# A change to a kernel

A Trainium2 kernel in raw Bass. Each change is traced through the code before it is run; then its result is given, and at the end why.

## The inputs

From the reference program:

~~~python
D_MODEL = 1024
BATCH = 1
SEQ = 512
DEPTH = 1
RET_HEADS = 4
RET_QK_DIM = 128
RET_V_DIM = 256
RET_CHUNK = 128
RET_QK_WIDTH = RET_HEADS * RET_QK_DIM
RET_V_WIDTH = RET_HEADS * RET_V_DIM
ROPE_BASE = 10000.0
SGU_GROUPS = 4
SGU_GROUP_DIM = 256
SGU_CHUNK = 128
SGU_WIDTH = SGU_GROUPS * SGU_GROUP_DIM
IN_WIDTHS = (RET_QK_WIDTH, RET_QK_WIDTH, RET_V_WIDTH, RET_V_WIDTH, SGU_WIDTH, SGU_WIDTH, D_MODEL, D_MODEL)
IN_WIDTH = 7168
IN_SPLITS = (512, 1024, 2048, 3072, 4096, 5120, 6144)
PEER_HEADS = 8
PEER_N_KEYS = 128
PEER_N_EXPERTS = PEER_N_KEYS * PEER_N_KEYS
PEER_KEY_DIM = 256
PEER_HALF = PEER_KEY_DIM // 2
PEER_TOPK = 16
PEER_TOKEN_BLOCK = 128
N_MOD = 6
EPS = 1e-6
_first_inputs = first_inputs
_narrow_inputs = first_inputs
DEPTH_2 = 2
CTX_LEN = 256
GRID_W = 64
BLOCK = 128
WINDOW = 128
NEG_INF = -1e30
H_A = 8
HKV_A = 2
G_A = H_A // HKV_A
HD_A = 64
SCALE_A = HD_A ** -0.5
H_B = 8
Q_LORA = 384
KV_LORA = 256
NOPE_B = 64
ROPE_B = 32
V_B = 64
W_C = 512
def setup_inputs(seed=0):
    out = dict(first_inputs(seed))
    for name, value in second_inputs(seed + 1).items():
        if name != "x":
            out[name + "_2"] = value
    return out
def setup_inputs(seed=0):
    import zlib
    import numpy as np
    out = dict(_drawn_inputs(seed))
    spreads = {}
    factors = {'c_2': 2.751,
     'ctx_2': 42.282,
     'c_ctx_2': 41.87,
     'b_mod_2': 8.0,
     'g_pre_2': 8.0,
     'g_post_2': 8.0,
     'sink_2': 8.0,
     'g_qa_2': 64.0,
     'w_qb_2': 37.139,
     'g_kva_2': 64.0,
     'w_kvb_2': 36.604,
     'conv_w_2': 2.753}
    for name, (base, spread) in spreads.items():
        noise = np.random.default_rng([zlib.crc32(name.encode()), seed]).standard_normal(out[name].shape)
        drawn = base * np.exp(spread * noise) if base else spread * noise
        out[name] = jnp.asarray(drawn.astype(out[name].dtype))
    for name, factor in factors.items():
        out[name] = (out[name] * factor).astype(out[name].dtype)
    return out
~~~

## The kernel

This version passes the check below. Parts that the changes do not touch are left out, as marked.

~~~python
import numpy as np
import concourse.bass as bass
from concourse import mybir
from contextlib import ExitStack
P = 128
D = 1024
T = 512
C = 256
A = T + C
KD = D // P
TX, TA = T // P, A // P
EPS = 1e-6
# ... lines 13 to 17 left out
HA, HDA, HB, NOPE, ROPE, VB = 8, 64, 8, 64, 32, 64
QKB = NOPE + ROPE
QL, KVL = 3, 2
# ... lines 21 to 24 left out
RING = 8
# ... lines 26 to 37 left out
KPT, GES = 8, 8
# ... lines 39 to 82 left out
        self.jobs, self.by_key, self.ranks = [], {}, {"A": 0, "V": 0}
# ... lines 84 to 86 left out
    def chunk(self, key, what, split=True):
# ... lines 88 to 98 left out
    def job(self, key, owner, frees=(), bank=None):
        j = Job()
        j.key, j.owner, j.fill, j.rank = key, owner, len(self.jobs), self.ranks[owner]
        j.bank = j.fill % RING if bank is None else bank
        j.before = self.in_bank.get(j.bank)
        self.in_bank[j.bank] = j
        j.split = min(len(self.splits) - 1 + self.look, self.limit)
        self.ranks[owner] += 1
        self.jobs.append(j)
        assert key not in self.by_key
        self.by_key[key] = j
        for c in frees:
            self.free[self.chunk_at[c]] = j.fill + 1
    def summed(self, key):
        self.summing[self.chunk_at[key]] = len(self.summing) + 1
def units(kind, l):
    out = []
    for heads in ([(h, h + 4) for h in range(4)] if kind == "A" else [(h,) for h in range(HB)]):
        for qb in range(TX):
            lo, hi = (max(qb - 1, 0), min(qb + 2, TX)) if kind == "A" else (0, TX)
# ... lines 119 to 124 left out
def make_plan():
    p = Plan()
    def lin(key, what, owner, n, cols=("x",)):
# ... lines 128 to 131 left out
    def rows(key, what, owner, beside, means=False):
# ... lines 133 to 226 left out
    for l in range(LAYERS):
        upd = l < LAYERS - 1
# ... lines 229 to 272 left out
        def rows_out(kind, us, u):
            _, _, lo, hi = us[u]
# ... lines 275 to 295 left out
        def attend_b():
            us = units("B", l)
            n = len(us) // 2
            for i in range(n + 2):
# ... lines 300 to 305 left out
                if 1 <= i <= n:
                    for u in (2 * i - 2, 2 * i - 1):
                        rows_out("B", us, u)
                if i >= 2:
                    p.job(("Y", "B", l, i - 2), "V")
        def heads(h):
            if h == 0:
                project(0)
            if h + 1 < HB:
                project(h + 1)
            else:
                p.limit = np.inf
        def project(h):
            p.chunk(("hb", l, h), ("hb", l, h), False)
            p.job(("hq", l, h, "x"), "V", [] if upd or h % 2 == 0 else [("hb", l, h)])
# ... lines 321 to 328 stand in the diff
                p.job((("z", b, l), f, c), "A", [(("z", b, l), f)] if c == xc[-1] else [])
        def branch(b):
            for f in range(2, 4):
                z_gate(b, f)
            if b < 2:
                for f in range(4):
# ... lines 335 to 418 left out
class Counts:
    def __init__(self, eng, plan):
        self.eng, self.plan = eng, plan
# ... lines 422 to 425 left out
    def inc(self, sem):
        self.made[sem.name] = self.made.get(sem.name, 0) + 1
        self.last = sem
        return 1
    def own(self):
        return self.last, self.at(self.last, self.made[self.last.name])
    def next(self, sem, n=1):
        self.taken[sem.name] = self.taken.get(sem.name, 0) + n
        return self.at(sem, self.taken[sem.name])
    def filling(self, filled, key):
        return self.at(filled, self.plan.by_key[key].fill + 1)
    def reading(self, sem, key):
        return self.at(sem, self.plan.by_key[key].rank + 1)
# ... lines 439 to 442 left out
        return (v_used, self.plan.summing[c]) if c in self.plan.summing else (filled, self.plan.free[c])
def build(nc, plan, d, out):
# ... lines 445 to 453 left out
    with ctx:
        def sb(name, shape, dt=f32):
            return ctx.enter_context(nc.sbuf_tensor(name, shape, dt))
# ... lines 457 to 461 left out
        mod = sb("mod", [P, 96, 3])
        scl1 = sb("scl1", [P, KD])
        scl2 = sb("scl2", [P, KD])
        pre = sb("pre", [P, LAYERS, 2, KD])
        post = sb("post", [P, LAYERS, 2, KD])
        rt0 = -(-nc.sbuf_base // 32) * 32
# ... lines 468 to 473 stand in the diff
        mv = sb("mv", [P, TX, 2])
        rs = sb("rs", [P, TX])
        warm = sb("warm", [P, 5])
        POOL = 45568
        pool0 = -(-nc.sbuf_base // 32) * 32
        sb("pool", [P, POOL + 8])
        def place(name, at, *dims, dt=f32):
            assert at + int(np.prod(dims)) <= POOL, name
            return nc.alloc_sbuf_tensor_at(name, [P, *dims], dt, offset=pool0 + 4 * at)
        WR = place("WR", 0, SLOTS, KD, P)
        WH, WL = place("WH", 4096, SLOTS, KD, P, dt=f32r), place("WL", 8192, SLOTS, KD, P, dt=f32r)
        X0 = 12288
        bank = [ctx.enter_context(nc.psum_tensor(f"bank{b}", [P, 512], f32)) for b in range(RING)]
        def sem(name):
            return ctx.enter_context(nc.semaphore(name))
        filled = sem("filled")
        act_read, dve_read = sem("act_read"), sem("dve_read")
        act_step, dve_step = sem("act_step"), sem("dve_step")
# ... lines 492 to 525 left out
        kt_ready = sem("kt_ready")
        hot_keys, hot_a, hot_b, hot_last = sem("hot_keys"), sem("hot_a"), sem("hot_b"), sem("hot_last")
        a_ready = sem("a_ready")
        t_full, t_hi, t_split = sem("t_full"), sem("t_hi"), sem("t_split")
        x_kept, x_back = sem("x_kept"), sem("x_back")
        res_ready = sem("res_ready")
# ... lines 532 to 537 stand in the diff
        raw_loaded, raw2_loaded, cs_ready = sem("raw_loaded"), sem("raw2_loaded"), sem("cs_ready")
        cr_ready, ch_high, ch_ready = sem("cr_ready"), sem("ch_high"), sem("ch_ready")
        resc_ready, gated_c, first_back = sem("resc_ready"), sem("gated_c"), sem("first_back")
        sink_in, sink_ready = sem("sink_in"), sem("sink_ready")
        os_ready, os_summed = sem("os_ready"), sem("os_summed")
        part_squared, mean_ready, root_ready = sem("part_squared"), sem("mean_ready"), sem("root_ready")
        out_ready = sem("out_ready")
        block = ctx.enter_context(nc.Block())
        def V(name, k=0, n=1):
            return vec[:, VEC[name] + k:VEC[name] + k + n]
        def col(t, tt):
            return t[:, tt * P:(tt + 1) * P]
        XT = place("XT", X0, KD, T)
# ... lines 551 to 596 left out
        X1 = place("X1", X0 + 4096, KD, T)
        gw = place("gw", F0 + 11264, KD, QUAD)
        Hxh, Hxl = place("Hxh", X0, KD, T, dt=f32r), place("Hxl", X0 + 4096, KD, T, dt=f32r)
        Hch, Hcl = place("Hch", X0 + 8192, KD, C, dt=f32r), place("Hcl", X0 + 10240, KD, C, dt=f32r)
        H2 = {"x": (Hxh, Hxl), "c": (Hch, Hcl)}
        B0 = X0 + 12288
        X2 = place("X2", B0 + 14336, KD, A)
        X2W = place("X2W", B0, KD, A)
        XC0 = place("XC0", B0 + 6144, KD, C)
        Cr, Cs = place("Cr", B0 + 8192, KD, C), place("Cs", B0 + 10240, KD, C)
        R4 = place("R4", B0, 3, T)
        LAT, KR = place("LAT", B0 + 1536, QL + KVL, A), place("KR", B0 + 5376, 1, A)
        SrowB = place("SrowB", B0 + 6144, 3, A)
# ... lines 610 to 615 stand in the diff
        SrowA = place("SrowA", B0 + 5376, 3, A)
        PTA = [place("PTA0", B0, 2, TX + 1, P), place("PTA1", B0 + 7680, 2, TX + 1, P)]
        least, total, esA = (place(n_, B0 + 20736 + 48 * i_, TA, HA) for i_, n_ in enumerate(("least", "total", "esA")))
        firsts = place("firsts", B0 + 20880, 8)
        M4 = place("M4", B0 + 9216, KD, A)
        vA = place("vA", B0 + 15360, TA, P)
        vT = place("vT", B0 + 7680, 1, A)
        kc, vc = tab[:, 3328:3584], tab[:, 3584:3840]
        yT = place("yT", B0, 4, A)
        y2h, y2l = place("y2h", B0 + 3072, 4, A, dt=f32r), place("y2l", B0 + 6144, 4, A, dt=f32r)
        SG, SG2 = place("SG", B0 + 19200, 2, A), place("SG2", B0 + 6144, 2, A)
        C1, ZP = place("C1", B0 + 15360, 2, A), place("ZP", B0 + 16896, 2, A + 4)
# ... lines 628 to 631 left out
        OR, squared = place("OR", B0, TX, D), place("squared", B0 + 4096, 4, TX, 256)
        sumq, mean3 = place("sumq", B0 + 8192, 4, TX), place("mean3", B0 + 8208, TX)
        rootq = place("rootq", B0 + 8216, TX)
        XB = place("XB", B0 + 15360, TX, D)
# ... lines 636 to 638 left out
        Srow = {n_: [t_[:, r, :] for r in range(3)] + [tab[:, 2560:2560 + A]]
                for n_, t_ in (("A", SrowA), ("B", SrowB))}
        PT = {"A": PTA, "B": PTB}
        def lat_sq(j):
            return SrowB[:, j, :] if j < 3 else PTB[1][:, :, :, :].rearrange("p a b c -> p a (b c)")[:, j - 3, :]
        def spread_at(f):
# ... lines 645 to 650 stand in the diff
            return slice(0, T if c == "x" else C)
        def work_c(l):
            return XC0 if l == 0 else X2W[:, :, T:A]
        @block.sync
        def _(sp):
            k = Counts(sp, plan)
            def load(n):
                if n >= SLOTS:
                    if n - SLOTS in plan.split_of:
                        sp.wait_ge(w_split, plan.split_of[n - SLOTS] + 1)
                    elif n - SLOTS in plan.mod_of:
# ... lines 662 to 679 left out
            def store_gates(tt, q):
                tb = (tt * (P // 4) + q) // 4
                sp.wait_ge(act_read, k.reading(act_read, ("g", tt, q)))
# ... lines 683 to 721 left out
            for c in range(2, NK):
# ... lines 723 to 731 left out
                t, part = (c + 4) // KPT, (c + 4) % KPT
                if 2 <= t < NK // KPT and part < GATE_PARTS:
                    load_gates(t, part * NTB // GATE_PARTS, (part + 1) * NTB // GATE_PARTS)
            for n in range(v0 + NK, len(plan.chunks)):
                load(n)
                if n == plan.chunk_at[("vac", 1)] + SLOTS:
                    sp.wait_ge(act_read, k.reading(act_read, ("xrow", KD - 1)))
                    sp.dma_start(rows_dram[:, :, :], XR[:, :, :]).then_inc(x_kept, 16)
            for t in range(TX):
                for half in range(2):
                    sp.wait_ge(out_ready, 2 * t + half + 1)
                    cols = slice(half * D // 2, (half + 1) * D // 2)
                    sp.dma_start(out[:, t, cols], XB[:, t, cols]).then_inc(out_done, 16)
            sp.wait_ge(out_done, 16 * 2 * TX)
        @block.gpsimd
        def _(pool):
# ... lines 748 to 760 left out
            for b in range(NK):
                if hot_in(b):
                    tt, q = hot_in(b)
                    n = tt * (P // 4) + q
                    if q == 0:
                        pool.wait_ge(dve_read, k.reading(dve_read, ("kt", tt)))
# ... lines 767 to 784 left out
        def _(pe):
# ... lines 786 to 794 left out
            def three(a, b):
                return [(a[0], b[0]), (a[1], b[0]), (a[0], b[1])]
            def fill(key, calls):
                before = plan.by_key[key].before
                if before:
                    free = act_read if before.owner == "A" else dve_read
                    pe.wait_ge(free, k.reading(free, before.key))
# ... lines 802 to 805 left out
            def product(key, out_cols, pairs, rows=P, tiles=None, per=1):
                def calls(b):
                    for n, (a, r) in enumerate(pairs):
                        if tiles is not None and n % per == 0:
                            pe.wait_ge(tiles, k.next(tiles))
                        yield nc.tensor.matmul(b[0:rows, out_cols], a, r, start=n == 0, stop=n == len(pairs) - 1)
                fill(key, calls)
            def in_halves(key, chunk, src, cols):
                before = plan.by_key[key].before
                free = act_read if before.owner == "A" else dve_read
                pe.wait_ge(free, k.reading(free, before.key))
# ... lines 817 to 824 left out
            def linear(key, chunk, src, cols, rows=P, tiles=None):
                wh, wl = halves(chunk)
                pairs = []
# ... lines 828 to 830 left out
            def by_tile(parts, src):
                banks = []
                for key, chunk, cols in parts:
                    before = plan.by_key[key].before
                    if before:
                        free = act_read if before.owner == "A" else dve_read
                        pe.wait_ge(free, k.reading(free, before.key))
# ... lines 838 to 847 left out
            def two_chunks(parts, src, cols):
                banks = []
                for key, _ in parts:
                    before = plan.by_key[key].before
                    free = act_read if before.owner == "A" else dve_read
                    pe.wait_ge(free, k.reading(free, before.key))
# ... lines 854 to 864 left out
            def out_rows(l):
                for pair in range(4):
# ... lines 867 to 871 left out
                    for tiles in groups:
                        for t in range(TX):
                            job = plan.by_key[(("wo", l), pair, t)]
                            if tiles[0] == 0:
                                free = act_read if job.before.owner == "A" else dve_read
                                pe.wait_ge(free, k.reading(free, job.before.key))
# ... lines 878 to 890 left out
            def token_rows(key, means=None):
                for pair in range(4):
# ... lines 893 to 898 left out
                    for t in range(TX):
                        pairs = []
# ... lines 901 to 970 left out
            def means():
                pe.wait_ge(act_read, k.reading(act_read, ("y", RET_H - 1, 1)))
# ... lines 973 to 1009 left out
            for f in range(17):
# ... lines 1011 to 1026 left out
                if f:
                    pe.wait_ge(act_read, k.reading(act_read, ("pq", f - 1)))
# ... lines 1029 to 1057 left out
            for c in range(NK):
                wh, wl = halves(("V", c))
                pe.wait_ge(t_split, k.next(t_split))
                for dd in V_ORDER:
                    if c == 0:
                        old = sums[dd].before
                        free = act_read if old.owner == "A" else dve_read
                        pe.wait_ge(free, k.reading(free, old.key))
                    pairs = three((wh[:, dd, :], wl[:, dd, :]), (ah[:, c % 4, :], al[:, c % 4, :]))
# ... lines 1067 to 1074 left out
            def first_sums():
                q = T // QUADS
                both = [plan.by_key[key] for key in (("pre", 0, "x"), ("final",))]
                for job in both:
                    free = act_read if job.before.owner == "A" else dve_read
                    pe.wait_ge(free, k.reading(free, job.before.key))
# ... lines 1081 to 1095 left out
            for l in range(LAYERS):
# ... lines 1097 to 1136 left out
                def values_out():
                    pe.wait_ge(act_read, k.reading(act_read, ("va", l, xc[-1])))
# ... lines 1139 to 1155 left out
                def attend_a():
                    us = units("A", l)
                    n = len(us) // 2
                    for i in range(n + 2):
                        if i < n and us[2 * i][1] == 0:
                            pe.wait_ge(qk_ready, k.next(qk_ready, 1 if i else 2))
                        for u, part in scores_of(us, 2 * i, 2 * i + 1) if i < n else ():
                            h, qb, lo, hi = us[u]
                            p0 = HDA * (h // 4)
                            q, kk = col(qA[p0:p0 + HDA, h % 4, :], qb), kA[p0:p0 + HDA, 0, :]
                            far = kk[:, T:A] if upd else kc[p0:p0 + HDA, :]
                            keys = far if part else kk[:, lo * P:hi * P]
# ... lines 1168 to 1177 left out
                        if i >= 2:
                            j = i - 2
                            lo, hi = us[2 * j][2:]
                            tiles = list(range(lo, hi)) + [TX, TX + 1]
                            pe.wait_ge(act_read, k.reading(act_read, ("T", "A", l, 2 * j + 1, 1 if len(tiles) > 4 else 0)
# ... lines 1183 to 1190 left out
                def project(h):
# ... lines 1192 to 1198 left out
                    for c in ("x", "c") if h % 2 == 0 else ():
                        product(("hk", l, h, c), slice(0, T if c == "x" else C),
                                [(wk[:, j, :], LAT[:, QL + j, xcols(c)]) for j in range(KVL)])
                def attend_b():
                    us = units("B", l)
                    n = len(us) // 2
                    for i in range(n + 2):
                        if i < n and us[2 * i][1] == 0:
                            h = us[2 * i][0]
                            if h == 0:
                                project(0)
                            if h + 1 < HB:
                                project(h + 1)
# ... lines 1212 to 1220 stand in the diff
                            for u in (2 * i - 2, 2 * i - 1):
                                rows_out("B", us, u)
                        if i >= 2:
                            j = i - 2
                            h, qb, lo, hi = us[2 * j]
                            tiles = list(range(lo, hi)) + [TX, TX + 1]
                            pe.wait_ge(act_read, k.reading(act_read, ("T", "B", l, 2 * j + 1, 1 if len(tiles) > 4 else 0)))
# ... lines 1228 to 1249 left out
                def merge(b):
# ... lines 1251 to 1254 left out
                    for f in range(8):
# ... lines 1256 to 1262 left out
                        for c in xc:
                            pairs = []
# ... lines 1265 to 1343 left out
        def _(act):
# ... lines 1345 to 1364 left out
            def filled_at(key):
                ahead(key)
                return k.filling(filled, key)
# ... lines 1368 to 1370 left out
            def out_of(key, dst, src_cols, func=ACT.Copy, rows=P, **kw):
                act.wait_ge(filled, filled_at(key))
# ... lines 1373 to 1375 left out
                act.activation(dst, src, func, **kw).then_inc(act_read, k.inc(act_read))
# ... lines 1377 to 1387 left out
            def shift(x, hi, scale, bias):
                for j in range(KD):
                    act.wait_ge(xr_ready, k.next(xr_ready))
                    act.activation(x[:, j, 0:T], x[:, j, 0:T], ACT.Identity,
                                   scale=scale(j), bias=bias(j)).then_inc(act_step, k.inc(act_step))
                    act.wait_ge(*k.own())
                    act.activation(hi[:, j, :], x[:, j, 0:T], ACT.Copy).then_inc(t_hi, k.inc(t_hi))
# ... lines 1395 to 1402 left out
            def high_tile(dst, src):
                act.activation(dst, src, ACT.Copy).then_inc(t_hi, k.inc(t_hi))
# ... lines 1405 to 1414 left out
            def vectors(j):
                if j >= 2:
                    act.wait_ge(filled, filled_at(("folded", j - 2)))
# ... lines 1418 to 1438 left out
            for f in range(8):
# ... lines 1440 to 1443 left out
                act.wait_ge(filled, filled_at(("qk", f)))
                b = bank[plan.by_key[("qk", f)].bank]
                act.activation(R1[:, f % 2, :], b[:, :], ACT.Copy, scale=by).then_inc(act_step, k.inc(act_step))
                act.activation(G1[0:64, f % 2, :], b[64:P, :], ACT.Copy, scale=by).then_inc(act_step, k.inc(act_step))
# ... lines 1448 to 1484 left out
            act.wait_ge(filled, filled_at(("ret_out", 7, "x")))
# ... lines 1486 to 1512 left out
            for f in range(17):
                for g in (0, 1) if f == 0 else (f + 1,) if f < 15 else ():
                    if g >= 2:
                        act.wait_ge(filled, filled_at(("sc", g - 2)))
# ... lines 1517 to 1527 left out
            def store_gelu(b):
                act.wait_ge(act_read, k.reading(act_read, ("U", b)))
                dma(ge_dram[b, :, :], geU[:, b % 2, :]).then_inc(ge_stored[b % 2], 16)
            def hot_weights(tt, q):
                n = tt * (P // 4) + q
                act.wait_ge(hot_keys, n + 1)
                for t in range(4):
                    c = 4 * q + t
                    hot = hotA[:, n % HOTS, t, :]
                    act.activation(hot, hot, ACT.Copy, scale=KT[:, tt % 2, 2, c:c + 1]).then_inc(hot_a, k.inc(hot_a))
# ... lines 1538 to 1566 left out
            S = plan.split_at
# ... lines 1568 to 1595 left out
            for l in range(LAYERS):
# ... lines 1597 to 1633 left out
                def queries_a():
                    for i, f in enumerate(KEY_FIRST):
                        if i >= 2:
                            ahead(("qa", l, KEY_FIRST[i - 1], xc[-1]))
                            act.wait_ge(qk_ready, (HB + len(KEY_FIRST)) * l + HB + i - 1)
# ... lines 1639 to 1642 left out
                        act.wait_ge(filled, filled_at(key))
                        b, turn = bank[plan.by_key[key].bank], SG[:, i % 2, 0:T]
                        act.activation(R4[:, i % 2, :], b[:, :], ACT.Copy).then_inc(act_step, k.inc(act_step))
                        for at in (0, 64):
                            act.activation(turn[at:at + 32, :], b[at + 32:at + 64, :], ACT.Copy)\
                                .then_inc(act_step, k.inc(act_step))
                        act.activation(turn[96:P, :], b[64:96, :], ACT.Copy).then_inc(act_step, k.inc(act_step))
# ... lines 1650 to 1652 left out
                def rows_out(kind, us, j):
                    if j >= 2:
                        act.wait_ge(filled, filled_at(("Y", kind, l, j - 2)))
# ... lines 1656 to 1664 left out
                def softmax_row(kind, us, u):
                    h, qb, lo, hi = us[u]
                    row = Srow[kind][u % 4][:, 0:(hi - lo) * P + C]
                    act.wait_ge(dve_read, dve_at(("S", kind, l, u, 1)))
                    act.activation(row, row, ACT.Exp, scale=-1.0, bias=least[:, qb, h:h + 1],
                                   accum_out=total[:, qb, h:h + 1]).then_inc(p_ready, k.inc(p_ready))
                def attend_a():
                    us = units("A", l)
                    n = len(us) // 2
                    for i in range(n + 2):
# ... lines 1675 to 1684 left out
                        if i == n:
# ... lines 1686 to 1688 left out
                            act.wait_ge(filled, filled_at(("Y", "A", l, n - 2)))
# ... lines 1690 to 1693 left out
                def project(h):
                    if h >= 2:
                        us = units("B", l)
                        old = max(n for n, u in enumerate(us) if u[0] == h - 2)
                        act.wait_ge(filled, filled_at(("S", "B", l, old, 1)))
                    elif h == 0:
# ... lines 1700 to 1706 stand in the diff
                                       bank[plan.by_key[("hk", l, h, c)].bank][NOPE:2 * NOPE, 0:n_], ACT.Copy)\
# ... lines 1708 to 1714 stand in the diff
                    for i in range(n + 2):
                        if i < n and us[2 * i][1] == 0:
                            if us[2 * i][0] == 0:
                                project(0)
                            if us[2 * i][0] + 1 < HB:
                                project(us[2 * i][0] + 1)
                        if 2 <= i < n:
# ... lines 1722 to 1727 stand in the diff
                            act.wait_ge(filled, filled_at(("Y", "B", l, n - 2)))
                        if i >= n:
                            z_gate(1, i - n)
                        if i == n:
                            rows_out("B", us, n - 1)
                def z_gate(b, f):
                    for c in xc:
                        out_of((("z", b, l), f, c), yT[:, f, xcols(c)], slice(0, T if c == "x" else C), ACT.Silu)
# ... lines 1736 to 1807 left out
                act.wait_ge(filled, filled_at(("gate", 2, l, 7, xc[-1])))
# ... lines 1809 to 1816 left out
                def projected(key, f, c, last):
                    n_ = T if c == "x" else C
                    act.wait_ge(filled, filled_at(key))
# ... lines 1820 to 1830 left out
                for pair in range(4) if not upd else ():
                    for t in range(TX):
                        key = (("wo", l), pair, t)
                        act.wait_ge(filled, filled_at(key))
# ... lines 1835 to 1870 left out
        def _(dve):
# ... lines 1872 to 1874 left out
            def low(n):
# ... lines 1876 to 1878 left out
                v.tensor_tensor(WL[:, n % SLOTS, :, :].rearrange("p a b -> p (a b)"),
                                WR[:, plan.splits[n] % SLOTS, :, :].rearrange("p a b -> p (a b)"),
                                WH[:, n % SLOTS, :, :].rearrange("p a b -> p (a b)").bitcast(f32),
                                ALU.subtract).then_inc(w_split, k.inc(w_split))
# ... lines 1883 to 1920 left out
            def bank_of(key):
                ahead(key)
                dve.wait_ge(filled, k.filling(filled, key))
                j = plan.by_key[key]
                assert j.owner == "V" and k.made.get(dve_read.name, 0) == j.rank, key
                return bank[j.bank]
            def low_tile(dst, src, hi):
                dve.wait_ge(t_hi, k.next(t_hi))
                v.tensor_tensor(dst, src, hi.bitcast(f32), ALU.subtract).then_inc(t_split, k.inc(t_split))
# ... lines 1930 to 1936 left out
            def biased(lo, hi):
                dve.wait_ge(mod_used, hi - MODS0)
# ... lines 1939 to 1944 left out
            def inverted(key, r_, w):
                dve.wait_ge(act_read, act_at(key))
                v.reciprocal(r_[:, 0:w // QUADS], r_[:, 0:w // QUADS]).then_inc(norm_ready, k.inc(norm_ready))
            def spread_norm(key, r_, w):
# ... lines 1949 to 1953 left out
                dve.wait_ge(act_read, act_at((*key, "to", SPREAD[1])))
# ... lines 1955 to 1960 left out
            def lowered_x(l, j):
                dve.wait_ge(t_hi, k.next(t_hi))
                v1(Hxl[:, j, :], X2W[:, j, 0:T], mod[:, 48 + 24 * l + j, 1:2], Hxh[:, j, :].bitcast(f32),
                   ALU.add, ALU.subtract).then_inc(h_ready, k.inc(h_ready))
# ... lines 1965 to 1968 left out
            def lowered_c(l, j):
                dve.wait_ge(ch_high, k.next(ch_high))
                v1(Hcl[:, j, :], work_c(l)[:, j, :], mod[:, 48 + 24 * l + j, 2:3], Hch[:, j, :].bitcast(f32),
                   ALU.add, ALU.subtract).then_inc(ch_ready, k.inc(ch_ready))
# ... lines 1973 to 2015 left out
            for f in range(8):
# ... lines 2017 to 2021 left out
                done = keys_ready if f == 7 else turned
# ... lines 2023 to 2043 left out
            for t in range(TX):
                done = ln_row if t == TX - 1 else dve_step
# ... lines 2046 to 2061 left out
            for h in range(RET_H):
                b = bank_of(("spread", h))
                for e in range(2):
                    f = 2 * h + e
                    done = dve_read if e else dve_step
# ... lines 2067 to 2133 left out
            def first_choice(i):
# ... lines 2135 to 2137 left out
                for tt in EARLY:
                    t_, n_ = tops[tt]
# ... lines 2140 to 2142 left out
                for tt in EARLY:
                    t_, n_ = tops[tt]
# ... lines 2145 to 2150 left out
                for tt in EARLY:
                    t_, n_ = tops[tt]
# ... lines 2153 to 2161 left out
            def choose(tt):
# ... lines 2163 to 2220 left out
                yield v1(cb, cb, float(4 - NC1 // 4), ca, ALU.add, ALU.subtract).then_inc(dve_step, k.inc(dve_step))
# ... lines 2222 to 2234 left out
                yield v.tensor_tensor(cb, cb, kk1, ALU.subtract).then_inc(dve_step, k.inc(dve_step))
# ... lines 2236 to 2255 left out
            def gates(done):
# ... lines 2257 to 2261 left out
                v.tensor_tensor(gg, gg, gsum[:, 0, 8:16].unsqueeze(2).to_broadcast([P, PH, PK]), ALU.mult)\
                    .then_inc(done, k.inc(done))
# ... lines 2264 to 2289 left out
            def hots(tt, q):
                n = tt * (P // 4) + q
                if q == 0:
                    dve.wait_ge(dve_read, k.reading(dve_read, ("kt", tt)))
# ... lines 2294 to 2342 left out
            S = plan.split_at
# ... lines 2344 to 2379 left out
            for l in range(LAYERS):
# ... lines 2381 to 2396 left out
                def queries_a():
                    for i, f in enumerate(KEY_FIRST):
                        dst = qA[:, f, :] if f < 4 else kA[:, 0, :]
                        tmp = SG[:, i % 2, 0:T]
                        dve.wait_ge(act_read, act_at(("qa", l, f, "x")))
# ... lines 2402 to 2405 left out
                        v.tensor_tensor(dst[:, 0:T], dst[:, 0:T], tmp, ALU.add).then_inc(qk_ready, k.inc(qk_ready))
                def attend_a():
                    us = units("A", l)
                    n = len(us) // 2
                    for i in range(n + 2):
# ... lines 2411 to 2413 left out
                        for u, part in scores_of(us, 2 * i, 2 * i + 1) if i < n else ():
                            h, qb, lo, hi = us[u]
# ... lines 2416 to 2421 left out
                            if part and nl:
                                dve.wait_ge(dve_read, k.reading(dve_read, ("S", "A", l, u, 0)))
                                bound = firsts[:, u % 8:u % 8 + 1]
                            v.tensor_tensor_reduce(Srow["A"][u % 4][:, at:at + n_], b[:, 0:n_], add, -HDA ** -0.5, bound,
                                                   ALU.add, ALU.min,
                                                   least[:, qb, h:h + 1] if part else firsts[:, u % 8:u % 8 + 1])\
# ... lines 2428 to 2433 left out
                        if i >= 2:
                            h, qb, _, _ = us[2 * (i - 2)]
# ... lines 2436 to 2443 left out
                                 total[:, 0:w // P, :].rearrange("p q (s f) -> p q s f", s=2))\
                        .then_inc(dve_step, k.inc(dve_step))
                def project(h):
                    b = bank_of(("hq", l, h, "x"))
                    if h >= 2:
                        us = units("B", l)
                        old = max(n for n, u in enumerate(us) if u[0] == h - 2)
                        dve.wait_ge(filled, k.filling(filled, ("S", "B", l, old, 1)))
                    t_ = rt if h % 2 else rk
                    v.tensor_tensor(QH[0:QKB, h % 2, 0:T], b[0:QKB, :], cosB[0:QKB, :], ALU.mult)\
                        .then_inc(dve_step, k.inc(dve_step))
# ... lines 2455 to 2468 stand in the diff
                            if us[2 * i][0] + 1 < HB:
                                project(us[2 * i][0] + 1)
                        if 2 <= i < n:
                            u = 2 * i - 3
                            dve.wait_ge(filled, k.filling(filled, ("T", "B", l, u, 1 if us[u][3] - us[u][2] > 2 else 0)))
                        for u, part in scores_of(us, 2 * i, 2 * i + 1) if i < n else ():
                            h, qb, lo, hi = us[u]
                            nl = (hi - lo) * P
                            at, n_ = (nl, C) if part else (0, nl)
                            b = bank_of(("S", "B", l, u, part))
                            bound = -NEG
                            if part and nl:
                                dve.wait_ge(dve_read, k.reading(dve_read, ("S", "B", l, u, 0)))
                                bound = firsts[:, u % 8:u % 8 + 1]
                            v.tensor_tensor_reduce(Srow["B"][u % 4][:, at:at + n_], b[:, 0:n_],
                                                   band[:, P:P + 1].to_broadcast([P, n_]), -QKB ** -0.5, bound,
                                                   ALU.add, ALU.min,
                                                   least[:, qb, h:h + 1] if part else firsts[:, u % 8:u % 8 + 1])\
                                .then_inc(dve_read, k.inc(dve_read))
                        if i >= 2:
                            h = us[2 * (i - 2)][0]
                            b = bank_of(("Y", "B", l, i - 2))
                            for s in range(2):
                                qb = us[2 * (i - 2) + s][1]
                                done = dve_read if s else dve_step
                                v.tensor_copy(YT[VB * (h % 2):VB * (h % 2 + 1), h // 2, qb * P:(qb + 1) * P],
                                              b[VB * s:VB * (s + 1), 0:P]).then_inc(done, k.inc(done))
                    dve.wait_ge(p_ready, k.next(p_ready, 2 * n))
                    v.reciprocal(inv[:, 0:w // P, :], total[:, 0:w // P, :]).then_inc(dve_step, k.inc(dve_step))
                def sum_low(c, j):
                    hi, lo = H2[c]
                    low_tile(lo[:, j, :], M4[:, j, xcols(c)], hi[:, j, :])
                def merge(b):
                    for f in range(8):
# ... lines 2503 to 2507 left out
                        for c in xc:
                            n_ = T if c == "x" else C
                            dve.wait_ge(act_read, act_at(("gate", b, l, f, c)))
# ... lines 2511 to 2515 left out
                            else:
                                t_ = rt[:, xcols(c)] if f % 2 else rk[:, xcols(c)]
                                v.tensor_tensor(t_, p_, s_, ALU.mult).then_inc(dve_read, k.inc(dve_read))
                                dve.wait_ge(*k.own())
                                done = dve_step if b < 2 else gated if c == "x" else gated_c
                                v.tensor_tensor(m_, m_, t_, ALU.add).then_inc(done, k.inc(done))
# ... lines 2522 to 2526 left out
                def branch(b):
# ... lines 2528 to 2530 left out
                    for f in range(4):
                        dve.wait_ge(act_read, act_at((("z", b, l), f, xc[-1])))
# ... lines 2533 to 2535 left out
                        for c in xc:
                            n_ = T if c == "x" else C
                            v.tensor_tensor(yT[:, f, xcols(c)], bank_of(("yt", b, l, f, c))[:, 0:n_],
                                            yT[:, f, xcols(c)], ALU.mult).then_inc(dve_read, k.inc(dve_read))
# ... lines 2540 to 2569 left out
                for f in range(4):
# ... lines 2571 to 2575 left out
                    for c, z0, n_ in spans:
                        dve.wait_ge(act_read, act_at(("cc", l, f, c)))
                        v.tensor_tensor(z[:, z0:z0 + n_], bank_of(("uc", l, f, c))[:, 0:n_],
                                        C1[:, f % 2, xcols(c)], ALU.mult).then_inc(dve_read, k.inc(dve_read))
# ... lines 2580 to 2595 left out
                    for c, _, n_ in spans:
                        dve.wait_ge(act_read, act_at(("zc", l, f, c)))
                        done = c_ready if c == xc[-1] else dve_step
                        v.tensor_tensor(y[:, xcols(c)], y[:, xcols(c)], C2[:, f % 2, xcols(c)], ALU.mult)\
                            .then_inc(done, k.inc(done))
# ... lines 2601 to 2606 left out
                def squares_added(key, f, c):
                    ahead(key)
                    if 1 <= f < KD - 1:
                        dve.wait_ge(os_ready, k.next(os_ready, 2 if f == 1 else 1))
                        done = os_summed if f == KD - 2 else dve_step
                        if f > 1:
                            dve.wait_ge(*added[c])
                        v.tensor_tensor(OS[:, 0, xcols(c)], OS[:, 0, xcols(c)], OS[:, f, xcols(c)], ALU.add)\
                            .then_inc(done, k.inc(done))
                        added[c] = k.own()
                def residual(f, c, done):
# ... lines 2618 to 2620 left out
                    v.tensor_tensor(X2[:, f, xcols(c)], X2[:, f, xcols(c)], OF[:, f, xcols(c)], ALU.add)\
                        .then_inc(done, k.inc(done))
# ... lines 2623 to 2627 left out
                for pair in range(4) if not upd else ():
                    for t in range(TX):
                        b = bank_of((("wo", l), pair, t))
                        dve.wait_ge(part_squared, k.next(part_squared))
                        cols = slice(pair * 256, (pair + 1) * 256)
                        v.tensor_tensor(OR[:, t, cols], b[:, 0:256], post_row[:, cols], ALU.mult)\
                            .then_inc(dve_read, k.inc(dve_read))
                        if pair == 3:
# ... lines 2636 to 2642 left out
                            for half in range(2):
                                cols = slice(half * D // 2, (half + 1) * D // 2)
# ... lines 2645 to 2767 left out
    plan = make_plan()
# ... lines 2769 to 2804 left out
~~~

## The check

Each version is built for the chip and then run in the instruction-level simulator with its race detector on. The run must end, and the outputs must be finite and agree with the reference within bounds. A version can fail by a data race, a semaphore race, a deadlock, NaN or inf, wrong values, a read of memory that it has not written, or a refusal by the build. The simulator fills memory that was never written with NaN and refuses most reads of bytes that still belong to an earlier tile. The race detector takes semaphore waits and drains, with what follows from them, as order. Queue order serves between TensorE's matmuls and transposes, except in the row-tile case below; on another engine it does not order a compute instruction's write after an earlier compute instruction's read, whatever the distance. It also counts as data races, when nothing orders them, two engines on one PSUM bank and 32-partition quadrant, reads included; two matmuls from different row tiles of one tiling mode into one bank and quadrant; and two Pool instructions in which different Q7 cores both read or both write the same 16 partitions, the cores being counted from each operand's start partition. A wait on an engine's compute instruction covers its earlier compute instructions. Most reads of SBUF or PSUM bytes last written under another tensor's name are refused, padding included.

## Change 1, to the kernel above

~~~diff
--- before.py
+++ after.py
@@ -321,8 +321,8 @@
             if upd:
                 p.job(("hq", l, h, "c"), "A", [] if h % 2 == 0 else [("hb", l, h)])
             if h % 2 == 0:
-                p.job(("hk", l, h, "x"), "A")
-                p.job(("hk", l, h, "c"), "A", [("hb", l, h)])
+                p.job(("hk", l, h, "x"), "A" if upd else "V")
+                p.job(("hk", l, h, "c"), "A" if upd else "V", [("hb", l, h)])
         def z_gate(b, f):
             p.chunk((("z", b, l), f), ("za", l, f) if b == 0 else ("in2", l, IN_AT["zb"], f))
             for c in xc:
@@ -468,6 +468,7 @@
         rt = sb("rt", [P, A])
         rk = sb("rk", [P, A])
         cond = nc.alloc_sbuf_tensor_at("cond", [P, D], f32, offset=rt0 + 4 * T)
+        rt_high = nc.alloc_sbuf_tensor_at("rt_high", [P, A], f32r, offset=rt0)
         tab = sb("tab", [P, 4096])
         nsink = sb("nsink", [P, 16])
         inv = sb("inv", [P, TA, 8])
@@ -532,6 +533,7 @@
         inv_ready = sem("inv_ready")
         qk_ready, kx_ready = sem("qk_ready"), sem("kx_ready")
         kr_ready = sem("kr_ready")
+        key_highs, query_full, query_high = sem("key_highs"), sem("query_full"), sem("query_high")
         p_ready = sem("p_ready")
         lat_ready = sem("lat_ready")
         c_ready = sem("c_ready")
@@ -610,6 +612,9 @@
         PTB = [place("PTB0", B0, 2, TA, P), place("PTB1", B0 + 8448, 2, TA, P)]
         QH, KH = place("QH", B0 + 9984, 2, A), place("KH", B0 + 11520, 2, A)
         KH2 = place("KH2", B0 + 19200, 2, A)
+        KHh = [place("KHh", B0 + 11520, 2, A, dt=f32r), place("KH2h", B0 + 19200, 2, A, dt=f32r)]
+        KHl, QHh = place("KHl", X0 + 8192, 4, A, dt=f32r), place("QHh", X0 + 11264, 2, T, dt=f32r)
+        QHl = place("QHl", B0 + 9984, 2, A, dt=f32r)
         vB = place("vB", B0 + 13056, TA, 512)
         YT = place("YT", B0 + 16128, 4, A)
         qA, kA = place("qA", B0 + 1536, 4, A), place("kA", B0 + 4608, 1, A)
@@ -645,6 +650,10 @@
             return (SG, SG2)[f // 2][:, f % 2, :]
         def keys_of(h):
             return (KH, KH2)[h % 4 // 2][:, h % 2, :]
+        def high_keys_of(h):
+            return KHh[h % 4 // 2][:, h % 2, :]
+        def first_query(us, i):
+            return 2 * i < len(us) and us[2 * i][1] == 0 and us[2 * i][0] + 1 < HB
         def xcols(c):
             return slice(0, T) if c == "x" else slice(T, A)
         def own_cols(c):
@@ -1212,9 +1221,13 @@
                             pe.wait_ge(qk_ready, k.next(qk_ready))
                         for u, part in scores_of(us, 2 * i, 2 * i + 1) if i < n else ():
                             h, qb, lo, hi = us[u]
-                            q, kk = col(QH[0:QKB, h % 2, :], qb), keys_of(h)[0:QKB, :]
-                            keys = kk[:, T:A] if part else kk[:, lo * P:hi * P]
-                            product(("S", "B", l, u, part), slice(0, C if part else (hi - lo) * P), [(q, keys)])
+                            cols = slice(T, A) if part else slice(lo * P, hi * P)
+                            if upd:
+                                pairs = [(col(QH[0:QKB, h % 2, :], qb), keys_of(h)[0:QKB, cols])]
+                            else:
+                                pairs = three([col(q[0:QKB, h % 2, :], qb) for q in (QHh, QHl)],
+                                              [kk[0:QKB, cols] for kk in (high_keys_of(h), KHl[:, h % 4, :])])
+                            product(("S", "B", l, u, part), slice(0, cols.stop - cols.start), pairs)
                         if i >= n:
                             z_gate(1, i - n)
                         if 1 <= i <= n:
@@ -1700,7 +1713,19 @@
                         act.wait_ge(kx_ready, k.next(kx_ready))
                     if upd:
                         out_of(("hq", l, h, "c"), QH[0:QKB, h % 2, T:A], slice(0, C), rows=QKB)
-                    for c in ("x", "c") if h % 2 == 0 else ():
+                    for c in ("x", "c") if h % 2 == 0 and not upd else ():
+                        n_ = T if c == "x" else C
+                        act.wait_ge(filled, filled_at(("hk", l, h, c)))
+                        b = bank[plan.by_key[("hk", l, h, c)].bank]
+                        if h:
+                            act.wait_ge(qk_ready, (HB + 5) * l + h)
+                        act.activation(rt_high[NOPE:2 * NOPE, xcols(c)], b[NOPE:2 * NOPE, 0:n_], ACT.Copy)\
+                            .then_inc(act_step, k.inc(act_step))
+                        act.activation(high_keys_of(h + 1)[0:NOPE, xcols(c)], b[NOPE:2 * NOPE, 0:n_], ACT.Copy)\
+                            .then_inc(act_step, k.inc(act_step))
+                        act.activation(high_keys_of(h)[0:NOPE, xcols(c)], b[0:NOPE, 0:n_], ACT.Copy)\
+                            .then_inc(key_highs, k.inc(key_highs))
+                    for c in ("x", "c") if h % 2 == 0 and upd else ():
                         n_ = T if c == "x" else C
                         act.wait_ge(filled, filled_at(("hk", l, h, c)))
                         act.activation(keys_of(h + 1)[0:NOPE, xcols(c)],
@@ -1708,7 +1733,15 @@
                             .then_inc(act_step, k.inc(act_step))
                         act.wait_ge(*k.own())
                         out_of(("hk", l, h, c), keys_of(h)[0:NOPE, xcols(c)], slice(0, n_), rows=NOPE)
-                    act.activation(keys_of(h)[NOPE:QKB, :], KR[NOPE:QKB, 0, :], ACT.Copy).then_inc(kr_ready, k.inc(kr_ready))
+                    if h < 4:
+                        kk = keys_of(h) if upd else high_keys_of(h)
+                        act.activation(kk[NOPE:QKB, :], KR[NOPE:QKB, 0, :], ACT.Copy).then_inc(kr_ready, k.inc(kr_ready))
+                    if h == 0 and not upd:
+                        query_highs(h)
+                def query_highs(h):
+                    act.wait_ge(query_full, k.next(query_full))
+                    act.activation(QHh[0:QKB, h % 2, :], QH[0:QKB, h % 2, 0:T], ACT.Copy)\
+                        .then_inc(query_high, k.inc(query_high))
                 def attend_b():
                     us = units("B", l)
                     n = len(us) // 2
@@ -1722,6 +1755,8 @@
                             rows_out("B", us, i - 1)
                         for u in (2 * i, 2 * i + 1) if i < n else ():
                             softmax_row("B", us, u)
+                        if first_query(us, i) and not upd:
+                            query_highs(us[2 * i][0] + 1)
                         if i == 1:
                             rows_out("B", us, 0)
                         if i == n:
@@ -2455,14 +2490,41 @@
                     v.tensor_tensor(t_[NOPE:QKB, 0:T], b[QKB:P, :], sinB[QKB:P, :], ALU.mult)\
                         .then_inc(dve_read, k.inc(dve_read))
                     dve.wait_ge(*k.own())
-                    dve.wait_ge(kr_ready, k.next(kr_ready))
+                    if upd and h < 4:
+                        dve.wait_ge(kr_ready, k.next(kr_ready))
+                    elif upd:
+                        key = ("hq", l, h, "c") if h % 2 else ("hk", l, h, "c")
+                        dve.wait_ge(act_read, k.reading(act_read, key))
                     q_ = QH[NOPE:QKB, h % 2, 0:T]
-                    v.tensor_tensor(q_, q_, t_[NOPE:QKB, 0:T], ALU.add)\
-                        .then_inc(qk_ready, k.inc(qk_ready))
+                    done = qk_ready if upd else query_full
+                    v.tensor_tensor(q_, q_, t_[NOPE:QKB, 0:T], ALU.add).then_inc(done, k.inc(done))
+                    for c in ("x", "c") if h % 2 == 0 and not upd else ():
+                        n_ = T if c == "x" else C
+                        b = bank_of(("hk", l, h, c))
+                        dve.wait_ge(key_highs, k.next(key_highs))
+                        v.tensor_tensor(KHl[0:NOPE, (h + 1) % 4, xcols(c)], b[NOPE:2 * NOPE, 0:n_],
+                                        rt_high[NOPE:2 * NOPE, xcols(c)].bitcast(f32), ALU.subtract)\
+                            .then_inc(dve_step, k.inc(dve_step))
+                        v.tensor_tensor(KHl[0:NOPE, h % 4, xcols(c)], b[0:NOPE, 0:n_],
+                                        high_keys_of(h)[0:NOPE, xcols(c)].bitcast(f32), ALU.subtract)\
+                            .then_inc(dve_read, k.inc(dve_read))
+                    if h < 4 and not upd:
+                        dve.wait_ge(kr_ready, k.next(kr_ready))
+                        v.tensor_tensor(KHl[NOPE:QKB, h % 4, :], KR[NOPE:QKB, 0, :],
+                                        high_keys_of(h)[NOPE:QKB, :].bitcast(f32), ALU.subtract)\
+                            .then_inc(dve_step, k.inc(dve_step))
+                    if h == 0 and not upd:
+                        query_lows(h)
+                def query_lows(h):
+                    dve.wait_ge(query_high, k.next(query_high))
+                    v.tensor_tensor(QHl[0:QKB, h % 2, 0:T], QH[0:QKB, h % 2, 0:T], QHh[0:QKB, h % 2, :].bitcast(f32),
+                                    ALU.subtract).then_inc(qk_ready, k.inc(qk_ready))
                 def attend_b():
                     us = units("B", l)
                     n = len(us) // 2
                     for i in range(n + 2):
+                        if i and first_query(us, i - 1) and not upd:
+                            query_lows(us[2 * i - 2][0] + 1)
                         if i < n and us[2 * i][1] == 0:
                             if us[2 * i][0] == 0:
                                 project(0)
~~~

### Trace

1. The diff, hunk by hunk.
- Plan `project`: the `hk` jobs are owned by "V" when not `upd`.
- `rt_high`: an f32r alias `[P, A]` at `rt0`, the bytes of `rt`.
- New semaphores `key_highs`, `query_full`, `query_high`.
- New placements: `KHh`/`KH2h` over `KH`/`KH2`, `KHl` at X0+8192, `QHh` at X0+11264, `QHl` over `QH` (B0+9984).
- Helpers `high_keys_of`, `first_query`.
- PE `attend_b`: three f32r products per score in the last layer.
- ACT `project`: high key copies, rope copy only for `h < 4`, `query_highs`.
- ACT `attend_b`: calls `query_highs`.
- DVE `project`: new waits, low keys, `query_lows`; DVE `attend_b` calls it.

2. Space. `KHl` takes 4·768 = 3072 words, X0+8192 to X0+11264. `QHh` takes 1024 words and ends at X0+12288 = B0. Together they cover exactly `Hch` and `Hcl`. Is `H2["c"]` still read after that in the last layer? ACT `z_gate` and DVE `merge` loop over `xc`. The line setting `xc` and the PE readers of `Hch` are left out, so this overlap is not decided here. `rt_high` adds no bytes.

3. Units in the last layer, l = 1. In the last layer `qb` runs over TX = 4, so there are 32 units, n = 16, and head h starts at i = 2h. `first_query(us, i)` holds for i = 0, 2, …, 12, which gives heads 1 to 7. With head 0 inside `project(0)`, ACT runs `query_highs` 8 times and DVE runs `query_lows` 8 times. `qk_ready` gets 8 increments, as before the change. `query_full`, `query_high`: 8 made, 8 taken. `key_highs`: 4 even heads × 2 = 8 made, 8 taken. `kr_ready`: 4 per layer made, 4 taken in either branch. All counts balance.

4. The absolute wait `act.wait_ge(qk_ready, (HB + 5) * l + h)`. The passing `queries_a` waits on `(HB + len(KEY_FIRST)) * l + HB + i - 1`, so B's increments come first in a layer, with a base of 13·l if `KEY_FIRST` has 5 entries (f < 4 for `qA`, one for `kA`). For h = 2 the value is 15, the second B increment, `query_lows(1)`. ACT reaches `project(2)` at i = 2 and ran `query_highs(1)` at i = 0. DVE runs `query_lows(1)` at the top of i = 1. No cycle forms. That increment also covers DVE's reads of `rt_high` in `project(0)` and of `rt` in `project(1)`. For h = 6 the value 19 is `query_lows(5)` at DVE i = 9, before ACT's i = 10. The wait orders ACT's `rt_high` write after DVE's earlier use of those bytes.

5. The other direction on `rt`. For odd h, `t_ = rt` and DVE writes `rt[64:96, 0:T]`. ACT's `rt_high[64:128]` writes of head h−1 are covered by DVE's `key_highs` waits in `project(h-1)`. DVE's own read of `rt_high[64:128, 0:T]` in `project(h-1)` must also be ordered before this write, and queue order does not do so. The waits in between:
- h = 1: `query_lows(0)` waits `query_high`, which ACT makes after `query_full`. `query_full` was incremented before the `rt_high` read, so that chain does not cover it. `bank_of(("hq", 1, 1, "x"))` waits `filled`. That fill covers the read if PE waited on `dve_read` of `hk` 0. In job order, `hq` 1 follows `hk` 0 "c" directly, and its bank's previous job is 8 jobs older. PE does not wait `qk_ready` before `project(1)`. Head 1 shares the chunk traffic, and any `ahead(key)` waits are left out.
- The printed lines give no wait between the `rt_high` read, which increments `dve_step`, and the `rt` write. Neither `dve.wait_ge(*k.own())` in `project(0)` nor the one in `project(1)` lies between them: the first precedes the read and the second follows the write.
- h = 3: DVE waits `filled` for the last score of head 1. PE reached that score after `qk_ready` from `query_lows(1)` and `dve_read` of bank predecessors. `project(2)` on DVE runs at i = 2, and the score at u = 7 (i = 3) is job number about 8 or more after `hk` 2, so it is plausibly ordered through the bank ring.
For h = 1 the write-after-read on `rt[64:96, 0:512]` stands unordered on every schedule: a data race.

6. Can `low(n)` inside `ahead` close this? It waits on ACT's split signal and increments `w_split`. An ACT instruction covers the read only if ACT had waited, directly or through another engine, on a DVE increment made with the read or later. Before `project(1)`, ACT's latest such wait is `query_full` (earlier than the read). PE waiting `w_split` for a low half issued after the read could cover it. The `hb` chunks carry `split=False`, so `hq` 1 does not wait on a split of its own. The printed lines leave the race open.

7. PSUM bank of `hk`. ACT reads quadrants 2–3, then 0–1, and increments `key_highs` last. DVE waits on it before reading, and releases with `dve_read`. `hq` is read by DVE alone. There is no bank conflict. Operands: one PSUM input each; PSUM and SBUF inputs both start at partition 64 or both at 0. `KR[64:96]` and the high keys start in the same quadrant.

8. `QHl` over `QH`. `query_lows` reads `QH` and writes `QHl` in place, after ACT's read (`query_high`), and PE reads only `QHl` and `QHh`. The next use of slot h%2 writes `QH[0:96, 0:T]` under its own name after the `filled` wait for head h−2. `QHh` slot reuse: `query_full` of head h follows that same wait. Both are closed.

9. Rope rows of keys for h ≥ 4. Slot h%4 keeps rows 64:96 from heads 0–3, under the same name in each layer (`KH` when `upd`, `KHh` otherwise). `KH2` shares bytes with `SG`, which is used outside `attend_b`. `KHl` rows are written under `KHl` before PE reads them, and `query_lows(h)` increments `qk_ready` after them on DVE. Overwriting slots h and h+1 at h = 4: ACT waited for the scores of head 2, which PE issues after those of heads 0 and 1. In the `upd` layer, h ≥ 4 waits `act_read` of the last ACT job of the head, which covers the key copies.

10. First writes over older bytes. `rt_high` at h = 0 has no `qk_ready` wait and relies on the `filled` wait for `hk` 0. `KHl` over `Hch` relies on `filled` of later PE jobs, which covers earlier PE reads. These look ordered, with some lines left out.

11. Weighing. Counts, names and space hold, and no deadlock appears. The one open fault is step 5: DVE reads `rt_high[64:128, 0:T]` in `project(0)` and then writes `rt[64:96, 0:T]` in `project(1)` of the last layer, with no printed wait between them. An unseen split wait could close it transitively. The forecast is a data race.

Verdict before the run: it fails with a data race (chance of passing: 36 in 100).

### Result

The version failed with a data race.

~~~text
RaceCondition: Single-core race (core 0)
WRITE(rt) without proper synchronization with prior op READ(rt_high_50) which is DVE instruction #2932, but this WRITE is only synchronized with DVE instructions through #2931.
Prior Instruction I-36261 : DVE TensorTensor wait:S[key_highs]>=1 out=[dt.float32r@KHl_141_set+768:[[3072, 64], [1, 512]]] in=[dt.float32@bank1_set+32768:[[512, 64], [1, 512]], dt.float32@rt_high_50_set+49152:[[768, 64], [1, 512]]] op=AluOpType.subtract  update:S[dve_step]++1
Current Instruction I-36273 : DVE TensorTensor out=[dt.float32@rt_set+49152:[[768, 32], [1, 512]]] in=[dt.float32@bank3_set+49152:[[512, 32], [1, 512]], dt.float32@tab_set+394752:[[4096, 32], [1, 512]]] op=AluOpType.mult  update:S[dve_read]++1
~~~

## Trying a fix

Step 5 found this fault: the message's #2932 is the `rt_high` read in `project(0)`, and its unordered WRITE(rt) is the `sinB` product in `project(1)`. Before that write, DVE needs a wait on its own `dve_read` of `hk` "c"; every odd head gets it.

~~~diff
--- before.py
+++ after.py
@@ -2486,4 +2486,6 @@
                         dve.wait_ge(filled, k.filling(filled, ("S", "B", l, old, 1)))
                     t_ = rt if h % 2 else rk
+                    if h % 2 and not upd:
+                        dve.wait_ge(dve_read, k.reading(dve_read, ("hk", l, h - 1, "c")))
                     v.tensor_tensor(QH[0:QKB, h % 2, 0:T], b[0:QKB, :], cosB[0:QKB, :], ALU.mult)\
                         .then_inc(dve_step, k.inc(dve_step))
~~~

The awaited increment comes from the last `rt_high` subtraction of the preceding even head, so it covers both reads, and the wait precedes any write to `rt`. DVE has already issued that increment, so no deadlock arises, and no count or space changes. The remaining risk is a second fault that this race hid, in the left-out users of `Hch`, `Hcl` or `SG`; the printed orders for the query and key slots look closed. Chance of passing: 83 in 100.

The patched version passed the check.

The pass confirms that the added wait closes the race, and the check reports no second fault behind it; the patched version was not run on a chip. The patch cures the fault and keeps the whole change. Heads 3, 5 and 7 were not tested without it. The forecast's "the last `rt_high` subtraction" is wrong: that one increments `dve_step`. The awaited `dve_read` belongs to the next subtraction, which reads `high_keys_of(h)`; the wait covers the earlier reads all the same.

## Why change 1 failed

The check's own rule decides the case: queue order on VectorE does not order a write after an earlier read. Before the change, the earlier use of `rt` in `project`, for odd h ≥ 3, was head h−2's add, covered through `qk_ready` and the `filled` wait. The Trainium skill, "VectorE: DVE Perf Modes", measures stale same-engine reads after writes. This pair is a write after a read, and no chip run of it is shown here, so harm on a chip is unclear.

The trace in hindsight. Step 5 decided it. Steps 5 and 6 left open whether an unseen `ahead` or `w_split` wait closed the pair; the result shows none does. The h = 3 case in step 5 was a guess ("plausibly ordered"); the first run stopped earlier, and the patched version waits for every odd h, so it stays unsettled. Steps 2 and 10 rested on left-out lines, and step 4 inferred five `KEY_FIRST` entries; the patched version keeps the lines they judged, so the check accepts them.

To carry over. When a change adds an alias over a scratch tile that VectorE also writes, list each new VectorE read of the alias. Find a semaphore wait or a drain that orders that read, directly or through another engine, before the next VectorE write of those bytes. A wait on a later VectorE compute instruction also covers the read. The same rule holds on ScalarE and GpSimd; between TensorE's matmuls and transposes queue order serves, except for two matmuls from different row tiles of one tiling mode into one bank and quadrant. Check the first trip separately, since waits guarded by `h >= 2` are absent there.
